# A change to a kernel

A Trainium2 kernel in Tile. Each change is traced through the code before it is run; then its result is given, and at the end why.

## The inputs

From the reference program:

~~~python
D_MODEL = 1024
BATCH = 1
SEQ = 512
DEPTH = 1
DN_HEADS = 8
DN_HEAD_DIM = 128
DN_DIM = DN_HEADS * DN_HEAD_DIM
DN_CHUNK = 64
CONV_WIDTH = 4
SGU_GROUPS = 8
SGU_GROUP_DIM = 128
SGU_DIM = SGU_GROUPS * SGU_GROUP_DIM
SGU_CHUNK = 128
N_GROUPS = 4
EXPERTS_PER_GROUP = 4
N_EXPERTS = N_GROUPS * EXPERTS_PER_GROUP
TOP_K_IN_GROUP = 2
EXPERT_FF = 256
DEEPNORM_ALPHA = (2.0 * DEPTH) ** 0.25
DEEPNORM_BETA = (8.0 * DEPTH) ** -0.25
LN_EPS = 1e-5
NORM_EPS = 1e-6
PROJ_SIZES = (3 * DN_DIM, DN_DIM, DN_HEADS, DN_HEADS, 2 * SGU_DIM, D_MODEL, D_MODEL)
PROJ_DIM = sum(PROJ_SIZES)
kernel_name = "hybrid_deltanet_sgu_hmoe_deepnorm"
_drawn_inputs = setup_inputs
def setup_inputs(seed: int = 0) -> dict:
    key = jax.random.key(seed)
    ks = jax.random.split(key, 24)
    f32 = jnp.float32
    nrm = lambda k, shape, scale: jax.random.normal(k, shape, f32) * scale
    dt = jnp.exp(jax.random.uniform(ks[4], (DEPTH, DN_HEADS), f32,
                                    minval=float(np.log(1e-3)), maxval=float(np.log(1e-1))))
    return {
        "x": nrm(ks[0], (BATCH, SEQ, D_MODEL), 1.0),
        "w_in": nrm(ks[1], (DEPTH, D_MODEL, PROJ_DIM), D_MODEL ** -0.5),
        "conv_w": nrm(ks[2], (DEPTH, CONV_WIDTH, 3 * DN_DIM), CONV_WIDTH ** -0.5),
        "a_log": jnp.log(jax.random.uniform(ks[3], (DEPTH, DN_HEADS), f32, minval=1.0, maxval=16.0)),
        "dt_bias": dt + jnp.log(-jnp.expm1(-dt)),
        "dn_norm_g": 1.0 + nrm(ks[5], (DEPTH, DN_HEAD_DIM), 0.1),
        "w_dn_out": nrm(ks[6], (DEPTH, DN_DIM, D_MODEL), DN_DIM ** -0.5),
        "sgu_ln_g": 1.0 + nrm(ks[7], (DEPTH, SGU_DIM), 0.1),
        "sgu_ln_b": nrm(ks[8], (DEPTH, SGU_DIM), 0.02),
        "spatial_w": nrm(ks[9], (DEPTH, SGU_GROUPS, SGU_CHUNK, SGU_CHUNK), 0.05),
        "spatial_b": 1.0 + nrm(ks[10], (DEPTH, SGU_GROUPS, SGU_CHUNK), 0.1),
        "w_sgu_out": nrm(ks[11], (DEPTH, SGU_DIM, D_MODEL), SGU_DIM ** -0.5),
        "w_out": nrm(ks[12], (DEPTH, D_MODEL, D_MODEL), D_MODEL ** -0.5 * DEEPNORM_BETA),
        "ln1_g": 1.0 + nrm(ks[13], (DEPTH, D_MODEL), 0.1),
        "ln1_b": nrm(ks[14], (DEPTH, D_MODEL), 0.02),
        "router_group_w": nrm(ks[15], (DEPTH, D_MODEL, N_GROUPS), D_MODEL ** -0.5),
        "router_group_b": nrm(ks[16], (DEPTH, N_GROUPS), 0.01),
        "router_expert_w": nrm(ks[17], (DEPTH, D_MODEL, N_EXPERTS), D_MODEL ** -0.5),
        "router_expert_b": nrm(ks[18], (DEPTH, N_EXPERTS), 0.01),
        "expert_w_gate": nrm(ks[19], (DEPTH, N_EXPERTS, D_MODEL, EXPERT_FF), D_MODEL ** -0.5),
        "expert_w_up": nrm(ks[20], (DEPTH, N_EXPERTS, D_MODEL, EXPERT_FF), D_MODEL ** -0.5),
        "expert_w_down": nrm(ks[21], (DEPTH, N_EXPERTS, EXPERT_FF, D_MODEL), EXPERT_FF ** -0.5 * DEEPNORM_BETA),
        "ln2_g": 1.0 + nrm(ks[22], (DEPTH, D_MODEL), 0.1),
        "ln2_b": nrm(ks[23], (DEPTH, D_MODEL), 0.02),
    }
def setup_inputs(seed=0):
    import zlib
    import numpy as np
    out = dict(_drawn_inputs(seed))
    spreads = {}
    factors = {'dn_norm_g': 2.798,
     'sgu_ln_g': 5.025,
     'sgu_ln_b': 45.889,
     'spatial_b': 2.847,
     'router_group_b': 26.886,
     'router_expert_b': 29.559,
     'ln2_b': 2.925}
    for name, (base, spread) in spreads.items():
        noise = np.random.default_rng([zlib.crc32(name.encode()), seed]).standard_normal(out[name].shape)
        drawn = base * np.exp(spread * noise) if base else spread * noise
        out[name] = __import__('jax').numpy.asarray(drawn.astype(out[name].dtype))
    for name, factor in factors.items():
        out[name] = (out[name] * factor).astype(out[name].dtype)
    return out
~~~

## The kernel

This version passes the check below. Parts that the changes do not touch are left out, as marked.

~~~python
import math
from contextlib import ExitStack
import numpy as np
import concourse.bass as bass
import concourse.tile as tile
from concourse import mybir
from concourse._compat import with_exitstack
F32 = mybir.dt.float32
F32R = mybir.dt.float32r
F16 = mybir.dt.float16
BF16 = mybir.dt.bfloat16
I32 = mybir.dt.int32
AF = mybir.ActivationFunctionType
ALU = mybir.AluOpType
AX = mybir.AxisListType
D = 1024
S = 512
NT = 4
H = 8
KT = 8
NE = 16
FF = 256
ALPHA = 2.0 ** 0.25
LN_EPS = 1e-5
NORM_EPS = 1e-6
NEG = -1e30
CAP = 128
NBLK = S // CAP
COLS = {"q": 0, "k": 1024, "v": 2048, "z": 3072, "ab": 4096, "u": 4112, "vs": 5136, "gdn": 6160, "gsgu": 7184}
@with_exitstack
def body(ctx: ExitStack, tc: tile.TileContext, P: dict, out, dbg=None):
    nc = tc.nc
    dbg = dbg or {}
    V, A, G, T, SP = nc.vector, nc.scalar, nc.gpsimd, nc.tensor, nc.sync
    psA = ctx.enter_context(tc.tile_pool(name="psA", bufs=4, space=bass.MemoryType.PSUM))
    psB = ctx.enter_context(tc.tile_pool(name="psB", bufs=4, space=bass.MemoryType.PSUM))
    dram = ctx.enter_context(tc.tile_pool(name="dram", bufs=1, space=bass.MemoryType.DRAM))
    AKB = 196
    CKB = 11.75
    n_all = int((AKB + CKB) * 256)
    first = nc.sbuf_base
    slab = nc.alloc_sbuf_tensor("slab", [128, n_all], F32)
    base = -(-first // 32) * 32
    uid = [0]
    def place(off, n, dt, parts=128):
        uid[0] += 1
        return nc.alloc_sbuf_tensor_at(f"r{uid[0]}", [parts, n], dt, offset=base + off * 4).ap()
    def shaped(ap, shape):
        names = "abcd"[:len(shape)]
        if len(shape) == 1:
            return ap
        return ap.rearrange(f"p ({' '.join(names)}) -> p {' '.join(names)}", **{n: v for n, v in zip(names[1:], shape[1:])})
    def reg(kb, *shape, dt=F32):
        n = int(np.prod(shape))
        o = int(round(kb * 256))
        assert o + n <= n_all, (kb, shape)
        return shaped(place(o, n, dt), shape)
    def regr(kb, *shape):
        return reg(kb, *shape, dt=F32R)
    def both(kb, *shape):
        return reg(kb, *shape), regr(kb, *shape)
    f_ = lambda ap: ap.bitcast(F32)
    def pa():
        t = psA.tile([128, 512], F32, name="pa")
        return t
    def pb():
        t = psB.tile([128, 512], F32, name="pb")
        return t
    def v3(ap, b=128):
        return ap.rearrange("p (a b) -> p a b", b=b)
    coff = [AKB * 256]
    def carve(off, shape, dt, parts=128):
        half = dt in (F16, BF16)
        n = int(np.prod(shape))
        w = (n + 1) // 2 if half else n
        assert off + w <= n_all, (off, shape)
        return shaped(place(off, n, dt, parts), shape), off + -(-w // 8) * 8
    def cst(*shape, dt=F32, parts=128):
        ap, coff[0] = carve(coff[0], shape, dt, parts)
        return ap
    def temps(kb, limit_kb):
        o = [int(kb * 256)]
        def get(*shape, dt=F32, parts=128):
            ap, o[0] = carve(o[0], shape, dt, parts)
            assert o[0] <= limit_kb * 256, (kb, o)
            return ap
        return get
# ... lines 88 to 92 left out
    def bcast(src_ap, n):
        return bass.AP(tensor=src_ap.tensor, offset=src_ap.offset, ap=[[0, 128], [1, n]])
    def brow(al, src_ap, n):
        t = al(n)
        SP.dma_start(t, bcast(src_ap, n))
        return t
    XR = reg(104, NT, D)
    XHI = regr(0, KT, S)
    XLO = regr(16, KT, S)
# ... lines 102 to 106 left out
    K = tc.keep_in_program_order
    WRAW = [32, 40, 48]
    WHI = [56, 64]
    wcnt = [0]
    def split(raw, lo, hi, eng=V, pin=lambda ins: ins):
        pin(A.activation(hi, raw, AF.Copy))
        pin(eng.tensor_tensor(lo, raw, f_(hi), ALU.subtract))
    def wfetch(src):
        i = wcnt[0]
        wcnt[0] += 1
        raw, lo = both(WRAW[i % 3], KT, 256)
        SP.dma_start(raw, src.rearrange("(k p) n -> p k n", p=128))
        return raw, lo, i
    def wload(src, eng=V, fetched=None):
        raw, lo, i = fetched or wfetch(src)
        hi = regr(WHI[i % 2], KT, 256)
        if fetched is None:
            split(raw, lo, hi, eng)
        else:
            for n in range(2):
                ks = slice(n * KT // 2, (n + 1) * KT // 2)
                split(raw[:, ks], lo[:, ks], hi[:, ks], eng, K)
        return hi, lo
    def wcol(name, cch):
        return w_in[:, COLS[name] + cch * 256:COLS[name] + (cch + 1) * 256]
    wab, wabl = both(183, KT, 16)
    wabh = et(KT, 16, dt=F32R)
    SP.dma_start(wab, w_in[:, COLS["ab"]:COLS["ab"] + 16].rearrange("(k p) n -> p k n", p=128))
    w_k0 = wfetch(wcol("k", 0))
# ... lines 136 to 148 left out
    def warm(n):
        p = pb()
        for _ in range(n):
            K(T.matmul(p[:, 0:128], ones, ones, start=True, stop=True))
    warm(8)
    for k in range(KT):
        p = pa()
        for i in range(NT):
# ... lines 157 to 159 left out
    colT = cst(128)
    def mm3(o, lh, ll, rh, rl, first, last, pin=lambda ins: ins):
        pin(T.matmul(o, lh, rh, start=first, stop=False))
        pin(T.matmul(o, lh, rl, start=False, stop=False))
        pin(T.matmul(o, ll, rh, start=False, stop=last))
    def chan_tile(w, j, rh=None, rl=None):
        whi, wlo = w
        p = pa()
        for k in range(KT):
            mm3(p, whi[:, k, j * 128:(j + 1) * 128], wlo[:, k, j * 128:(j + 1) * 128],
                XHI[:, k, :] if rh is None else rh(k), XLO[:, k, :] if rl is None else rl(k),
                k == 0, k == KT - 1)
        return p
    def tok_tile(w, i, lh=None, ll=None):
        whi, wlo = w
        p = pa()
        ts = slice(i * 128, (i + 1) * 128)
        for k in range(KT):
            mm3(p[:, :256], (XHI if lh is None else lh)[:, k, ts], (XLO if ll is None else ll)[:, k, ts],
                whi[:, k, :], wlo[:, k, :], k == 0, k == KT - 1)
        return p[:, :256]
    HC = (H, NT)
    split(wab, wabl, wabh, V, K)
    w_k0 = wload(None, V, w_k0)
    p = pa()
    for k in range(KT):
        mm3(p[:16], wabh[:, k, :], wabl[:, k, :], XHI[:, k, :], XLO[:, k, :], k == 0, k == KT - 1)
    p2 = pb()
    T.transpose(p2[:, :128], rows, ident)
# ... lines 189 to 234 left out
    gcd = dram.tile([32, 128], F32, name="gcd")
    SP.dma_start(gcd, gcT)
    QK = reg(136, NT, H, 128)
    DM = QK
# ... lines 239 to 248 left out
    VT = reg(104, NT, H, 128)
    AT = reg(120, NT, H, 128)
    XM = reg(152, NT, H, 128)
    YM = reg(168, NT, H, 128)
    CONV = [192, 194]
    ccnt = [0]
    def scratch(*shape):
        ccnt[0] += 1
        return reg(CONV[ccnt[0] % 2], *shape)
    def conv_silu(p, n, dst):
        acc = scratch(S)
        wc = lambda j: colT[:, j * 24 + n:j * 24 + n + 1]
        A.activation(acc, p, AF.Copy, scale=wc(3))
        for s in (1, 2, 3):
            V.scalar_tensor_tensor(acc[:, s:], p[:, :S - s], wc(3 - s), acc[:, s:], op0=ALU.mult, op1=ALU.add)
        A.activation(dst, acc, AF.Silu)
# ... lines 265 to 289 left out
    PRD = reg(160, 1024)
    XD = reg(184, 32, 32)
    XDT = reg(188, 32, 32)
    dA = dram.tile([4, 32, 32, 32], F32, name="dA")
    dX = dram.tile([4, 32, 32, 32], F32, name="dX")
    dY = dram.tile([4, 32, 32, 32], F32, name="dY")
# ... lines 296 to 309 left out
    def inv_step(t):
        prd = PRD[:, :t * t].rearrange("p (s j) -> p s j", j=t)
        V.tensor_tensor(prd, XD[:, :t, :t], ADt[:, :t, t:t + 1].to_broadcast([128, t, t]), ALU.mult)
        V.tensor_reduce(XD[:, t, :t], prd.rearrange("p s j -> p j s"), axis=AX.X, op=ALU.add, negate=True)
# ... lines 314 to 382 left out
    SS = reg(184, H, 128)
    QS = reg(188, H, 128)
    KD = reg(192, H, 128)
# ... lines 386 to 433 left out
    Z = reg(152, NT, D)
# ... lines 435 to 441 left out
    def rsqrt(y, t, a):
        n = t.shape[1]
        yi, ti = y.bitcast(I32), t.bitcast(I32)
        V.tensor_scalar(yi, ti, 1, None, op0=ALU.logical_shift_right)
        V.tensor_tensor(yi, magic.to_broadcast([128, n]), yi, ALU.subtract)
        for _ in range(3):
            V.tensor_tensor(a, y, y, ALU.mult)
            V.scalar_tensor_tensor(a, a, -0.5, t, op0=ALU.mult, op1=ALU.mult)
            V.scalar_tensor_tensor(y, a, 1.5, y, op0=ALU.add, op1=ALU.mult)
    OHI = regr(72, NT, H, 128)
    OLO = regr(88, NT, H, 128)
# ... lines 453 to 469 left out
    UG = [both(168 + 2 * gi, S) for gi in range(8)]
# ... lines 471 to 475 left out
    VS = reg(104, NT, D)
# ... lines 477 to 481 left out
    WSR = reg(120, 8, 128)
    WST = reg(124, 8, 128)
    EG = reg(128, 8, 128)
    SP.dma_start(WSR, P["spatial_w"][0].rearrange("g t s -> t g s"))
    G.affine_select(out=WSR, in_=WSR, compare_op=ALU.is_ge, fill=0.0, base=0, pattern=[[0, 8], [-1, 128]],
                    channel_multiplier=1)
    for hh in range(2):
        p = pb()
        for u in range(4):
            T.transpose(p[:, u * 128:(u + 1) * 128], WSR[:, hh * 4 + u], ident)
        A.activation(WST[:, hh * 4:hh * 4 + 4], v3(p), AF.Copy)
    SP.dma_start(EG.rearrange("p a b -> p (a b)"), bcast(P["spatial_b"][0], 1024))
    for hh in range(2):
        p = pb()
        T.matmul(p, ones, WST[:, hh * 4:hh * 4 + 4], start=True, stop=True)
        for u in range(4):
            gi = hh * 4 + u
            V.scalar_tensor_tensor(EG[:, gi], p[:, u * 128:(u + 1) * 128], colT[:, 104 + gi:105 + gi], EG[:, gi],
                                   op0=ALU.mult, op1=ALU.add)
    st, mv = cst(NT, 4, 6), cst(NT, 2)
    lnt, rst, lna, nmr = (cst(NT) for _ in range(4))
    def ln_part(ap, i, n, parts):
        w = D // parts
        V.bn_stats(st[:, i, n], ap[:, n * w:(n + 1) * w])
    def rstd_steps(c):
        yi = rst.bitcast(I32)
        V.tensor_scalar(yi[:, c], lnt.bitcast(I32)[:, c], 1, None, op0=ALU.logical_shift_right)
        V.tensor_tensor(yi[:, c], magic, yi[:, c], ALU.subtract)
        V.tensor_scalar(lnt[:, c], lnt[:, c], -0.5, None, op0=ALU.mult)
        for _ in range(3):
            V.tensor_scalar(lna[:, c], rst[:, c], rst[:, c], lnt[:, c], op0=ALU.mult, op1=ALU.mult)
            V.tensor_scalar(rst[:, c], lna[:, c], 1.5, rst[:, c], op0=ALU.add, op1=ALU.mult)
    def ln_stats(i, parts):
        V.bn_aggr(mv[:, i], st[:, i, 0:parts])
        c = slice(i, i + 1)
        V.tensor_scalar(lnt[:, c], mv[:, i, 1:2], LN_EPS, None, op0=ALU.add)
        rstd_steps(c)
        V.scalar_tensor_tensor(nmr[:, c], mv[:, i, 0:1], -1.0, rst[:, c], op0=ALU.mult, op1=ALU.mult)
    for i in range(NT):
        ln_part(VS[:, i], i, 0, 2)
        ln_part(VS[:, i], i, 1, 2)
        ln_stats(i, 2)
        V.tensor_scalar(VS[:, i], VS[:, i], rst[:, i:i + 1], nmr[:, i:i + 1], op0=ALU.mult, op1=ALU.add)
    GHI = regr(136, 8, S)
    SG = [reg(184, 4, 128), reg(186, 4, 128)]
    for gi in range(8):
        p = pb()
        for i in range(NT):
            T.matmul(p[:, i * 128:(i + 1) * 128], VS[:, i, gi * 128:(gi + 1) * 128], WST[:, gi], start=True, stop=True)
        s_ = SG[gi % 2]
        V.scalar_tensor_tensor(s_, v3(p), colT[:, 96 + gi:97 + gi], EG[:, gi, None, :].to_broadcast([128, 4, 128]),
                               op0=ALU.mult, op1=ALU.add)
        u_, gl_ = UG[gi]
        G.tensor_tensor(u_, u_, s_.rearrange("p a b -> p (a b)"), ALU.mult)
        A.activation(GHI[:, gi], u_, AF.Copy)
        V.tensor_tensor(gl_, u_, f_(GHI[:, gi]), ALU.subtract)
    YHI = regr(104, 8, S)
    YLO = regr(152, 8, S)
    SIG = [reg(184, S), reg(186, S)]
    YT = [reg(188, S), reg(190, S)]
    HT = reg(120, NT, D)
    for i in range(NT):
        SP.dma_start(HT[:, i, :], x_in[:, i, :])
    for cch in range(4):
        cols = slice(cch * 256, (cch + 1) * 256)
        w1 = wload(wcol("gdn", cch))
        for j in range(2):
            p = chan_tile(w1, j)
            A.activation(SIG[j], p, AF.Sigmoid)
        w2 = wload(P["w_dn_out"][0][:, cols])
        for j in range(2):
            p = chan_tile(w2, j, lambda k: OHI[:, :, k], lambda k: OLO[:, :, k])
            V.tensor_tensor(YT[j], p, SIG[j], ALU.mult)
        w3 = wload(wcol("gsgu", cch))
        for j in range(2):
            p = chan_tile(w3, j)
            A.activation(SIG[j], p, AF.Sigmoid)
        w4 = wload(P["w_sgu_out"][0][:, cols])
        for j in range(2):
            n = cch * 2 + j
            p = chan_tile(w4, j, lambda k: GHI[:, k], lambda k: UG[k][1])
            V.tensor_tensor(SIG[j], p, SIG[j], ALU.mult)
            G.tensor_tensor(YT[j], YT[j], SIG[j], ALU.add)
            A.activation(YHI[:, n], YT[j], AF.Copy)
            V.tensor_tensor(YLO[:, n], YT[j], f_(YHI[:, n]), ALU.subtract)
    GR_RAW = [0, 8, 16, 24, 72, 80, 88, 96, 136, 144, 168, 176, 104, 112, 64]
    GR_HI = [56, 32, 40, 48]
    order = []
    for e in range(NE + 1):
        if e < NE:
            order += [(e, 0), (e, 1)]
        if e > 0:
            order.append((e - 1, 2))
    raws, ready = {}, {}
    def eload(n):
        if n >= len(order):
            return
        e, part = order[n]
        kb = GR_RAW[n % len(GR_RAW)]
        if part < 2:
            raw, lo = both(kb, 4, 512)
            ks = slice(part * 512, part * 512 + 512)
            SP.dma_start(raw[:, :, 0:FF], P["expert_w_gate"][0][e][ks].rearrange("(k p) f -> p k f", p=128))
            SP.dma_start(raw[:, :, FF:512], P["expert_w_up"][0][e][ks].rearrange("(k p) f -> p k f", p=128))
        else:
            raw, lo = both(kb, 2, D)
            SP.dma_start(raw, P["expert_w_down"][0][e].rearrange("(k p) d -> p k d", p=128))
        raws[order[n]] = raw, lo
    def esplit(n, eng=None):
        if n >= len(order):
            return
        e, part = order[n]
        raw, lo = raws[order[n]]
        kb = GR_HI[n % len(GR_HI)]
        hi = regr(kb, 4, 512) if part < 2 else regr(kb, 2, D)
        ready[order[n]] = hi, lo
        halves = (slice(0, 2), slice(2, 4)) if part < 2 else (slice(0, 1), slice(1, 2))
        for s in halves:
            K(A.activation(hi[:, s], raw[:, s], AF.Copy))
        def rest(eng):
            for s in halves:
                K(eng.tensor_tensor(lo[:, s], raw[:, s], f_(hi[:, s]), ALU.subtract))
        if eng == "later":
            return rest
        rest(eng or (V if part < 2 or e > 13 else G))
    LNR = reg(184, 2, D)
    def ln_rows(gname, bname, dst):
        SP.dma_start(dst[:, 0], bcast(P[gname][0], D))
        SP.dma_start(dst[:, 1], bcast(P[bname][0], D))
    ln_rows("ln1_g", "ln1_b", LNR)
    wr = reg(192, KT, 20)
    SP.dma_start(wr[:, :, 0:4], P["router_group_w"][0].rearrange("(k p) n -> p k n", p=128))
    SP.dma_start(wr[:, :, 4:20], P["router_expert_w"][0].rearrange("(k p) n -> p k n", p=128))
    late = temps(early[0] / 256, early[1] / 256)
    rb = late(20)
    SP.dma_start(rb[:, 0:4], bcast(P["router_group_b"][0], 4))
    SP.dma_start(rb[:, 4:20], bcast(P["router_expert_b"][0], 16))
    wrs = late(2, 20)
    wrg = cst(KT, 20)
    V.tensor_tensor(wrg, wr, colT[:, 120:128, None].to_broadcast([128, KT, 20]), ALU.mult)
    V.tensor_reduce(wrs[:, 1], wrg.rearrange("p k n -> p n k"), axis=AX.X, op=ALU.add)
    V.tensor_tensor(wrg, wr, colT[:, 112:120, None].to_broadcast([128, KT, 20]), ALU.mult)
    V.tensor_reduce(wrs[:, 0], wrg.rearrange("p k n -> p n k"), axis=AX.X, op=ALU.add)
    p = pb()
    T.matmul(p[:, 0:40], ones, wrs, start=True, stop=True)
    gsb = late(2, 20)
    V.tensor_copy(gsb[:, 0], p[:, 0:20])
    V.tensor_tensor(gsb[:, 1], p[:, 20:40], rb, ALU.add)
    wo = P["w_out"][0]
    wq, po = {}, {}
    def out_half(cch, i, hh):
        whi, wlo = wq[cch]
        if hh == 0:
            po[cch, i] = pa()
        p = po[cch, i][:, 0:256]
        ts = slice(i * 128, (i + 1) * 128)
        for k in range(hh * 4, hh * 4 + 4):
            mm3(p, YHI[:, k, ts], YLO[:, k, ts], whi[:, k], wlo[:, k], k == 0, k == KT - 1,
                *([K] if cch > 1 else []))
        if hh == 1:
            hc = HT[:, i, cch * 256:(cch + 1) * 256]
            V.scalar_tensor_tensor(hc, hc, ALPHA, p, op0=ALU.mult, op1=ALU.add)
            ln_part(HT[:, i], i, cch, 4)
    for cch in range(4):
        wq[cch] = wload(wo[:, cch * 256:(cch + 1) * 256])
        if cch < 2:
            for i in range(NT):
                for hh in range(2):
                    out_half(cch, i, hh)
    for n in range(12):
        eload(n)
    hD = dram.tile([S, D], F32, name="hD")
    lg = late(NT, 20)
# ... lines 655 to 675 left out
    PT = [reg(192 + n, 2, 128) for n in range(4)]
    RO = reg(54, NT, 2, 128, dt=BF16)
    EO, EA, rk2 = cst(NT, 2, 16), cst(NT, 16, dt=BF16), cst(NT, 2)
    TE = late(NT, 2, 2, 16, dt=BF16)
    cmp, ra, rb_, oh2, s16 = rt(5, 4, 4), rt(5, 4), rt(5, 4), rt(2, 5, 4), rt(16)
    def normalize(i, w):
        a, b = HT[:, i, 0:w], HT[:, i, w:D]
        A.activation(b, b, AF.Identity, scale=rst[:, i:i + 1], bias=nmr[:, i:i + 1])
        G.tensor_tensor(b, b, LNR[:, 0, w:D], ALU.mult)
        G.tensor_tensor(b, b, LNR[:, 1, w:D], ALU.add)
        V.scalar_tensor_tensor(a, a, rst[:, i:i + 1], LNR[:, 1, 0:w], op0=ALU.mult, op1=ALU.add)
    ptc, plg, ptl = [0], {}, {}
    def transposes(i, cch):
        p = pb()
        for u in range(2):
            k = cch * 2 + u
            K(T.transpose(p[:, u * 128:(u + 1) * 128], HT[:, i, k * 128:(k + 1) * 128], ident))
        ptl[i, cch] = PT[ptc[0] % 4]
        ptc[0] += 1
        A.activation(ptl[i, cch], v3(p[:, 0:256]), AF.Copy)
    def logits_part(i, cch):
        if cch == 0:
            plg[i] = pa()
        for u in range(2):
            k = cch * 2 + u
            K(T.matmul(plg[i][:20, :128], wrg[:, k, :], ptl[i, cch][:, u], start=k == 0, stop=k == KT - 1))
        if cch == 3:
            A.activation(lgT, plg[i][:20, :128], AF.Copy)
    def rank_one_hot(ro, rk, i):
        for n in range(2):
            V.tensor_scalar(ro[:, i, n], irb, rk[:, i, n:n + 1], None, op0=ALU.is_equal)
# ... lines 707 to 712 left out
        A.activation(lns[:, c], mv[:, i, 1:2], AF.Sqrt, bias=eps1)
        V.tensor_scalar(lnt[:, c], mv[:, i, 1:2], -0.5, -0.5 * LN_EPS, op0=ALU.mult, op1=ALU.add)
        a, b = HT[:, i, 0:w], HT[:, i, w:D]
        V.scalar_tensor_tensor(a, a, mv[:, i, 0:1], LNR[:, 0, 0:w], op0=ALU.subtract, op1=ALU.mult)
        V.reciprocal(rst[:, c], lns[:, c])
        V.tensor_scalar(lna[:, c], rst[:, c], rst[:, c], lnt[:, c], op0=ALU.mult, op1=ALU.mult)
        V.tensor_scalar(rst[:, c], lna[:, c], 1.5, rst[:, c], op0=ALU.add, op1=ALU.mult)
        V.scalar_tensor_tensor(nmr[:, c], mv[:, i, 0:1], -1.0, rst[:, c], op0=ALU.mult, op1=ALU.mult)
        A.activation(b, b, AF.Identity, scale=rst[:, i:i + 1], bias=nmr[:, i:i + 1])
        G.tensor_tensor(b, b, LNR[:, 0, w:D], ALU.mult)
        G.tensor_tensor(b, b, LNR[:, 1, w:D], ALU.add)
        V.scalar_tensor_tensor(a, a, rst[:, i:i + 1], LNR[:, 1, 0:w], op0=ALU.mult, op1=ALU.add)
        stored[i] = SP.dma_start(hD[i * 128:(i + 1) * 128], HT[:, i])
        V.scalar_tensor_tensor(lgb, gsb[:, 0], nmr[:, i:i + 1], gsb[:, 1], op0=ALU.mult, op1=ALU.add)
        V.scalar_tensor_tensor(lg[:, i], plt[:, :20], rst[:, i:i + 1], lgb, op0=ALU.mult, op1=ALU.add)
        gj = lambda ap: ap.rearrange("p (g j) -> p g j", j=4)
        lj = gj(lg[:, i])
        full = [128, 5, 4, 4]
        V.tensor_tensor(cmp, lj[:, :, None, :].to_broadcast(full), lj[:, :, :, None].to_broadcast(full), ALU.is_ge)
        V.tensor_tensor(cmp, cmp, below[:, None].to_broadcast(full), ALU.mult)
        V.tensor_reduce(ra, cmp, axis=AX.X, op=ALU.add)
        V.tensor_reduce(rb_, cmp.rearrange("p g j k -> p g k j"), axis=AX.X, op=ALU.add)
        V.tensor_tensor(ra, ra, rb_, ALU.subtract)
        V.tensor_tensor(oh2, ra[:, None].to_broadcast([128, 2, 5, 4]),
                        places[:, :, None].to_broadcast([128, 2, 5, 4]), ALU.is_le)
        goh = oh2[:, 0, 0, :, None].to_broadcast([128, 4, 4])
        V.tensor_tensor(gj(EA[:, i]), oh2[:, 1, 1:5], goh, ALU.mult)
        V.tensor_tensor(gj(EO[:, i, 0]), oh2[:, 0, 1:5], goh, ALU.mult)
        V.tensor_tensor(EO[:, i, 1], EA[:, i], EO[:, i, 0], ALU.subtract)
    def ranks(i):
        p = pb()
        for m in range(i + 1):
            K(T.matmul(p[:, 0:16], upper_s if m == i else ones_b, EA[:, m], start=m == 0, stop=m == i))
        for n in range(2):
            V.scalar_tensor_tensor(s16, EO[:, i, n], 1.0, p[:, 0:16], op0=ALU.mult, op1=ALU.mult,
                                   accum_out=rk2[:, i, n:n + 1])
        rank_one_hot(RO, rk2, i)
        V.tensor_scalar(TE[:, i, :, 0], EO[:, i], float(128 * i), None, op0=ALU.mult)
        V.tensor_scalar(TE[:, i, :, 1], EO[:, i], pid, None, op0=ALU.mult)
    stored = {}
    for step in """c20a c20b c21a t00 c21b l00 t01 c22a l01 t02 c22b l02 t10 c30a l10 t11 c30b l11 t12 c31a t03 l12
                   c31b l03 t20 c32a f0 t13 l20 t21 c32b l13 l21 t22 c23a f1 t23 l22 r0 c23b l23 t30 c33a f2 l30 t31
                   r1 c33b l31 t32 l32 t33 r2 l33 f3 w8 r3""".split():
        kind, v = step[0], [int(x) for x in step[1:3] if x.isdigit()]
        if kind == "c":
            out_half(v[0], v[1], int(step[3] == "b"))
        else:
            {"t": transposes, "l": logits_part, "f": finish, "r": ranks, "w": warm}[kind](*v)
    eload(12)
    with tc.issue_after(stored[NT - 1].ins):
        eload(13)
    nxt = [2]
    def splits(n=1):
        for _ in range(n):
            esplit(nxt[0])
            nxt[0] += 1
    NL = 12
    sli, idx, gsl = cst(NT, 2, dt=I32), cst(16, dt=I32), cst(16)
    rke = cst(NE - NL, NT)
    rkv = rke.rearrange("p e i -> p i e")
    def rank_tokens(dst, ro):
        p = pb()
        for i in range(NT):
            for n in range(2):
                for m in range(2):
                    K(T.matmul(p[:, 0:16], ro[:, i, n], TE[:, i, n, m], start=i + n + m == 0,
                               stop=i == NT - 1 and n + m == 2))
        V.tensor_copy(dst, p[:, 0:16])
    p = pb()
    for i in range(NT):
        K(T.matmul(p[:, 0:16], ones_b, EA[:, i], start=i == 0, stop=i == NT - 1))
    rank_tokens(idx, RO)
    cmx = rt(1)
    V.tensor_reduce(cmx, p[:, 0:16], axis=AX.X, op=ALU.max)
    cmi = cst(1, dt=I32)
    V.tensor_copy(cmi, cmx)
    XG = [reg(o, D) for o in (184, 188, 192, 160, 164)]
    def gather(e):
        if e < NE:
            return G.indirect_dma_start(out=XG[e % 5], out_offset=None, in_=hD,
                                        in_offset=bass.IndirectOffsetOnAxis(ap=idx[:, e:e + 1], axis=0))
    earlier = esplit(0, "later")
    gather(0)
    second = gather(1)
    gt = cst(NT, 2)
    ge, pg, gm = rt(NT, 4), rt(NT), rt(NT)
    V.tensor_reduce(gm, lg[:, :, 0:4], axis=AX.X, op=ALU.max)
    V.tensor_tensor(ge, lg[:, :, 0:4], gm[:, :, None].to_broadcast([128, NT, 4]), ALU.subtract)
    A.activation(ge, ge, AF.Exp)
    V.tensor_reduce(pg, ge, axis=AX.X, op=ALU.add)
    V.tensor_scalar(pg, pg, ALPHA, None, op0=ALU.mult)
    ml, e2, t1, eid, s32 = rt(NT, 2), rt(NT), rt(NT), cst(NT, 2), rt(NT, 2, 16)
    V.tensor_tensor(s32, EO, lg[:, :, None, 4:20].to_broadcast([128, NT, 2, 16]), ALU.mult)
    V.tensor_reduce(ml, s32, axis=AX.X, op=ALU.add)
    V.tensor_tensor(e2, ml[:, :, 1], ml[:, :, 0], ALU.subtract)
    A.activation(e2, e2, AF.Exp)
    V.scalar_tensor_tensor(t1, e2, 1.0, pg, op0=ALU.add, op1=ALU.mult)
    V.reciprocal(gt[:, :, 0], t1)
    V.tensor_tensor(gt[:, :, 1], gt[:, :, 0], e2, ALU.mult)
    V.tensor_tensor(s32, EO, iof[:, None, None, :].to_broadcast([128, NT, 2, 16]), ALU.mult)
    V.tensor_reduce(eid, s32, axis=AX.X, op=ALU.add)
    yO = dram.tile([(NBLK - 1) * NE * CAP, D], F32, name="yO")
    iD = dram.tile([NE * (NBLK - 1), CAP, 1], I32, name="iD")
    with tc.issue_after(second.ins):
        most = nc.values_load(cmi[0:1, 0:1], min_val=0, max_val=S,
                              skip_runtime_bounds_check_because="a count of tokens")
    gto = cst(NT, 2)
    with tc.If(most > CAP):
        OW, OX, OXT, OY = reg(40, 2048), reg(160, D), reg(164, KT, 128), reg(160, D)
        OS, OFT = reg(164, FF), reg(165, FF)
        ORO = reg(164, NT, 2, 128, dt=BF16)
        oidx, ork, oi = cst(NBLK - 1, 16, dt=I32), cst(NT, 2), cst(1, dt=I32)
        V.tensor_scalar(gto, rk2, float(CAP), None, op0=ALU.is_ge)
        V.tensor_tensor(gto, gt, gto, ALU.mult)
        for b in range(1, NBLK):
            V.tensor_scalar(ork, rk2, float(CAP * b), None, op0=ALU.subtract)
            for i in range(NT):
                rank_one_hot(ORO, ork, i)
            rank_tokens(oidx[:, b - 1], ORO)
            SP.dma_start(iD.rearrange("(e b) p o -> p b (e o)", b=NBLK - 1)[:, b - 1], oidx[:, b - 1])
        with tc.For_i(0, NE, 1) as eo:
            wex = lambda nm, r: P[nm][0][bass.ds(eo, 1)].rearrange("o (k p) f -> p (o k) f", p=128)[:, r]
            for b in range(1, NBLK):
                SP.dma_start(oi, iD[bass.ds(eo * (NBLK - 1) + (b - 1), 1)].rearrange("b p o -> p (b o)"))
                G.indirect_dma_start(out=OX, out_offset=None, in_=hD,
                                     in_offset=bass.IndirectOffsetOnAxis(ap=oi[:, 0:1], axis=0))
                for hh in range(2):
                    p = pb()
                    for u in range(4):
                        k = hh * 4 + u
                        T.transpose(p[:, u * 128:(u + 1) * 128], OX[:, k * 128:(k + 1) * 128], ident)
                    V.tensor_copy(OXT[:, hh * 4:hh * 4 + 4], v3(p))
                p = pa()
                OGU = OW.rearrange("p (k f) -> p k f", f=512)
                for hh in range(2):
                    ks = slice(hh * 4, hh * 4 + 4)
                    SP.dma_start(OGU[:, :, 0:FF], wex("expert_w_gate", ks))
                    SP.dma_start(OGU[:, :, FF:512], wex("expert_w_up", ks))
                    for k in range(4):
                        T.matmul(p, OXT[:, hh * 4 + k], OGU[:, k], start=hh + k == 0, stop=hh * 4 + k == KT - 1)
                A.activation(OS, p[:, 0:FF], AF.Silu)
                V.tensor_tensor(OS, OS, p[:, FF:512], ALU.mult)
                p = pb()
                for f in range(2):
                    T.transpose(p[:, f * 128:(f + 1) * 128], OS[:, f * 128:(f + 1) * 128], ident)
                V.tensor_copy(OFT, p[:, 0:256])
                OD = OW.rearrange("p (k d) -> p k d", d=D)
                SP.dma_start(OD, wex("expert_w_down", slice(0, 2)))
                for n in range(2):
                    p = pa()
                    ns = slice(n * 512, (n + 1) * 512)
                    for f in range(2):
                        T.matmul(p, OFT[:, f * 128:(f + 1) * 128], OD[:, f, ns], start=f == 0, stop=f == 1)
                    V.tensor_copy(OY[:, ns], p)
                SP.dma_start(yO[bass.ds(eo * ((NBLK - 1) * CAP) + (b - 1) * CAP, CAP)], OY)
        osl, oslf = cst(NT, 2, dt=I32), cst(NT, 2)
        V.tensor_scalar(oslf, rk2, float(-CAP), 0.0, op0=ALU.add, op1=ALU.max)
        V.scalar_tensor_tensor(oslf, eid, float((NBLK - 1) * CAP), oslf, op0=ALU.mult, op1=ALU.add)
        V.tensor_copy(osl, oslf)
        for i in range(NT):
            for n in range(2):
                G.indirect_dma_start(out=OX, out_offset=None, in_=yO,
                                     in_offset=bass.IndirectOffsetOnAxis(ap=osl[:, i, n:n + 1], axis=0))
                V.scalar_tensor_tensor(HT[:, i], OX, gto[:, i, n:n + 1], HT[:, i], op0=ALU.mult, op1=ALU.add)
    A.activation(gto[:, 0, 0:1], ones[:, 0:1], AF.Silu)
    warm(10)
    later = esplit(1, "later")
    behind = V.memset(gto[:, 0, 1:2], 0.0)
    with tc.issue_after(behind.ins):
        earlier(V)
        GE, GB = cst(NT, 2, 16), cst(NT, 2, 3, 16, dt=BF16)
        V.tensor_tensor(GE, EO, gt[:, :, :, None].to_broadcast([128, NT, 2, 16]), ALU.mult)
        for n in range(3):
            V.tensor_copy(GB[:, :, :, n], GE)
            if n < 2:
                V.tensor_tensor(GE, GE, GB[:, :, :, n], ALU.subtract)
        ZROW = NL * CAP
        slf, ovr = cst(NT, 2), cst(NT, 2)
        V.tensor_scalar(ovr, rk2, float(CAP), None, op0=ALU.is_ge)
        V.scalar_tensor_tensor(slf, eid, float(CAP), rk2, op0=ALU.mult, op1=ALU.add)
        V.scalar_tensor_tensor(slf, ovr, float(ZROW), slf, op0=ALU.mult, op1=ALU.add)
        V.tensor_scalar(sli, slf, float(ZROW), None, op0=ALU.min)
        rs4 = cst(NT, NE - NL, 2)
        V.tensor_tensor(rs4.rearrange("p i e n -> p i n e"), EO[:, :, :, NL:NE],
                        rk2[:, :, :, None].to_broadcast([128, NT, 2, NE - NL]), ALU.mult)
        V.tensor_reduce(rkv, rs4, axis=AX.X, op=ALU.add)
        V.scalar_tensor_tensor(rkv, EA[:, :, NL:NE], -1.0, rkv, op0=ALU.add, op1=ALU.add)
    XGH, XGL = regr(152, KT, 128), regr(156, KT, 128)
    SGB, FHH = cst(FF), cst(2, 128, dt=F32R)
    FHL = carve(mixer_only, (2, 128), F32R)[0]
    yD = dram.tile([ZROW + 1, D], F32, name="yD")
    Y_LAST = [(regr(o, D), regr(o + 4, D)) for o in (136, 144, 168, 176)]
    OHT = [regr(o, S) for o in (188, 190, 192, 194)]
    def turn(e, hh):
        if e >= NE:
            return
        p = pb()
        for u in range(4):
            k = hh * 4 + u
            K(T.transpose(p[:, u * 128:(u + 1) * 128], XG[e % 5][:, k * 128:(k + 1) * 128], ident))
        hs = slice(hh * 4, hh * 4 + 4)
        K(A.activation(XGH[:, hs], v3(p), AF.Copy))
        K(V.tensor_tensor(XGL[:, hs], v3(p), f_(XGH[:, hs]), ALU.subtract))
    pgu = {}
    used = [0]
    def kmm3(*args):
        K(T.matmul(args[0], args[1], args[3], start=args[5], stop=False))
        K(T.matmul(args[0], args[1], args[4], start=False, stop=False))
        K(T.matmul(args[0], args[2], args[3], start=False, stop=args[6]))
    def gate_up(e, part):
        if e >= NE:
            return
        if part == 0:
            pgu[e] = pa()
        wh, wl = ready[(e, part)]
        for k in range(4):
            kk = part * 4 + k
            kmm3(pgu[e], XGH[:, kk], XGL[:, kk], wh[:, k], wl[:, k], kk == 0, kk == KT - 1)
        used[0] += 1
        eload(used[0] - 1 + len(GR_RAW))
    def down(e, n):
        wh, wl = ready[(e, 2)]
        p = pa()
        ns = slice(n * 512, (n + 1) * 512)
        for f in range(2):
            kmm3(p, FHH[:, f], FHL[:, f], wh[:, f, ns], wl[:, f, ns], f == 0, f == 1)
        if n == 1:
            used[0] += 1
            eload(used[0] - 1 + len(GR_RAW))
        w_ = gsl[:, e:e + 1]
        yo = XG[(e + 2) % 5]
        if e >= NL:
            yh, yl = Y_LAST[e - NL]
            K(A.activation(yh[:, ns], p, AF.Copy, scale=w_))
            K(V.scalar_tensor_tensor(yl[:, ns], p, w_, f_(yh[:, ns]), op0=ALU.mult, op1=ALU.subtract))
        elif n == 0:
            K(V.tensor_scalar(yo[:, ns], p, w_, None, op0=ALU.mult))
        else:
            K(A.activation(yo[:, ns], p, AF.Copy, scale=w_))
            SP.dma_start(yD[e * CAP:(e + 1) * CAP], yo)
    def swiglu(e):
        if e < NE:
            K(A.activation(SGB, pgu[e][:, 0:FF], AF.Silu))
            K(V.tensor_tensor(SGB, SGB, pgu[e][:, FF:512], ALU.mult))
    acc = {}
    def rows_of_last(i, n, ms, pool=pb):
        if ms[0] == 0:
            acc[i, n] = pool()
        for m in ms:
            for y in Y_LAST[m]:
                K(T.matmul(acc[i, n], OHT[m][:, i * 128:(i + 1) * 128], y[:, n * 512:(n + 1) * 512],
                           start=m == 0 and y is Y_LAST[m][0], stop=m == NE - NL - 1 and y is Y_LAST[m][1]))
    EPS2 = LN_EPS / ALPHA ** 2
    eps2 = cst(1)
    G.memset(eps2, EPS2)
    G.memset(SGB[0:1], 0.0)
    for n in range(4):
        SP.dma_start(yD[ZROW:ZROW + 1, n * 256:(n + 1) * 256], SGB[0:1])
    for e in range(2, 5):
        gather(e)
    turn(0, 0)
    turn(0, 1)
    later(V)
    splits()
    gate_up(0, 0)
    p = pb()
    for i in range(NT):
        for n in range(2):
            T.matmul(p[:, 0:48], RO[:, i, n], GB[:, i, n].rearrange("p a b -> p (a b)"),
                     start=i + n == 0, stop=i == NT - 1 and n == 1)
    V.tensor_copy(gsl, p[:, 0:16])
    V.tensor_tensor(gsl, gsl, p[:, 16:32], ALU.add)
    V.tensor_tensor(gsl, gsl, p[:, 32:48], ALU.add)
    eload(14)
    turn(1, 0)
    splits()
    gate_up(0, 1)
    turn(1, 1)
    swiglu(0)
    splits()
    rkD = dram.tile([(NE - NL) * NT, 128], F32, name="rkD")
    p = pb()
    T.transpose(p[:(NE - NL) * NT, :128], rke.rearrange("p e i -> p (e i)"), ident)
    rkT = cst(128, parts=(NE - NL) * NT)
    A.activation(rkT, p[:(NE - NL) * NT, :128], AF.Copy)
    SP.dma_start(rkD, rkT)
    for e in range(NE):
        gate_up(e + 1, 0)
        if e < NE - 2:
            splits()
        p = pb()
        for f in range(2):
            K(T.transpose(p[:, f * 128:(f + 1) * 128], SGB[:, f * 128:(f + 1) * 128], ident))
        K(A.activation(FHH, v3(p[:, 0:256]), AF.Copy))
        K(V.tensor_tensor(FHL, v3(p[:, 0:256]), f_(FHH), ALU.subtract))
        turn(e + 2, 0)
        if e == NE - 1:
            rows_of_last(1, 0, (0, 1))
        gate_up(e + 1, 1)
        splits()
        turn(e + 2, 1)
        gather(e + 5)
        if e == NL - 2:
            OHR = reg(24, NE - NL, NT, 128)
            SP.dma_start(OHR, bass.AP(tensor=rkD.tensor, offset=rkD.offset,
                                      ap=[[0, 128], [NT * 128, NE - NL], [128, NT], [1, 128]]))
        swiglu(e + 1)
        splits()
        down(e, 0)
        down(e, 1)
        if e == NE - 2:
            rows_of_last(0, 0, (0, 1))
            rows_of_last(0, 1, (0, 1))
        if e == NL:
            YG = [[reg(o + 4 * n, D) for n in range(2)] for o in (72, 80, 88, 96)]
            for i in range(NT):
                for n in range(2):
                    K(G.indirect_dma_start(out=YG[i][n], out_offset=None, in_=yD,
                                           in_offset=bass.IndirectOffsetOnAxis(ap=sli[:, i, n:n + 1], axis=0)))
            for i in range(NT):
                for n in range(2):
                    K(G.tensor_tensor(HT[:, i], HT[:, i], YG[i][n], ALU.add))
        if e == NL:
            for m in range(NE - NL):
                K(V.tensor_scalar(OHT[m], OHR[:, m].rearrange("p i t -> p (i t)"), pid, None, op0=ALU.is_equal))
        if e == NE - 3:
            LNR2 = reg(160, 2, D)
            ln_rows("ln2_g", "ln2_b", LNR2)
    out_v = out.rearrange("b (i p) d -> p (b i) d", p=128)
    lsm, lnm, lss, lsd = cst(NT, 2), cst(NT), cst(NT), cst(NT)
    K(A.activation(lsd[:, 0:1], eps2, AF.Sqrt))
    JUNK = reg(32, NT, D)
    def total(i):
        for n in range(2):
            h_ = HT[:, i, n * 512:(n + 1) * 512]
            K(V.scalar_tensor_tensor(h_, acc[i, n], 1.0, h_, op0=ALU.mult, op1=ALU.add, accum_out=lsm[:, i, n:n + 1]))
        K(V.tensor_scalar(lnm[:, i:i + 1], lsm[:, i, 0:1], lsm[:, i, 1:2], -1.0 / D, op0=ALU.add, op1=ALU.mult))
        K(A.activation(JUNK[:, i], HT[:, i], AF.Square, bias=lnm[:, i:i + 1], accum_out=lss[:, i:i + 1]))
        K(A.activation(lsd[:, i:i + 1], lss[:, i:i + 1], AF.Sqrt, scale=1.0 / D, bias=eps2))
    def inv_std(i):
        c = slice(i, i + 1)
        K(V.tensor_scalar(lnt[:, c], lss[:, c], -0.5 / D, -0.5 * EPS2, op0=ALU.mult, op1=ALU.add))
        K(V.reciprocal(rst[:, c], lsd[:, c]))
        K(V.tensor_scalar(lna[:, c], rst[:, c], rst[:, c], lnt[:, c], op0=ALU.mult, op1=ALU.mult))
        K(V.tensor_scalar(rst[:, c], lna[:, c], 1.5, rst[:, c], op0=ALU.add, op1=ALU.mult))
        K(V.tensor_tensor(nmr[:, c], lnm[:, c], rst[:, c], ALU.mult))
    def half1(i, w):
        a = HT[:, i, 0:w]
        K(V.scalar_tensor_tensor(a, a, lnm[:, i:i + 1], LNR2[:, 0, 0:w], op0=ALU.add, op1=ALU.mult))
    def half2(i, w):
        a, b = HT[:, i, 0:w], HT[:, i, w:D]
        K(A.activation(b, b, AF.Identity, scale=rst[:, i:i + 1], bias=nmr[:, i:i + 1]))
        K(V.scalar_tensor_tensor(a, a, rst[:, i:i + 1], LNR2[:, 1, 0:w], op0=ALU.mult, op1=ALU.add))
        K(G.tensor_tensor(b, b, LNR2[:, 0, w:D], ALU.mult))
        K(G.tensor_tensor(b, b, LNR2[:, 1, w:D], ALU.add))
        if i == NT - 1:
            SP.dma_start(out_v[:, i, 0:w], a)
            SP.dma_start(out_v[:, i, w:D], b)
        else:
            SP.dma_start(out_v[:, i], HT[:, i])
    for i, n in ((0, 0), (0, 1), (1, 0)):
        rows_of_last(i, n, (2,))
    for i, n in ((0, 0), (0, 1), (1, 0)):
        rows_of_last(i, n, (3,))
    ALL = tuple(range(NE - NL))
    for i, n, pool in ((1, 1, pa), (2, 0, pa), (2, 1, pa), (3, 0, pa), (3, 1, pb)):
        rows_of_last(i, n, ALL, pool)
    W2 = [448, 448, 576, 896]
    total(0)
    half1(0, W2[0])
    for i in range(NT):
        if i + 1 < NT:
            total(i + 1)
        inv_std(i)
        half2(i, W2[i])
        if i + 1 < NT:
            half1(i + 1, W2[i + 1])
_INS = ["x", "w_in", "conv_w", "a_log", "dt_bias", "dn_norm_g", "w_dn_out", "sgu_ln_g", "sgu_ln_b", "spatial_w",
        "spatial_b", "w_sgu_out", "w_out", "ln1_g", "ln1_b", "router_group_w", "router_group_b", "router_expert_w",
        "router_expert_b", "expert_w_gate", "expert_w_up", "expert_w_down", "ln2_g", "ln2_b"]
def kernel(**inputs):
    import concourse.bacc as bacc
    from concourse.bass_utils import run_bass_kernel_spmd
    nc = bacc.Bacc("TRN2", target_bir_lowering=False, num_devices=1)
    arrays, params = {}, {}
    for name in _INS:
        a = np.ascontiguousarray(inputs[name])
        arrays[f"in_{name}_dram"] = a
        params[name] = nc.dram_tensor(f"in_{name}_dram", a.shape, mybir.dt.from_np(a.dtype), kind="ExternalInput").ap()
    out = nc.dram_tensor("out_0_dram", (1, S, D), F32, kind="ExternalOutput").ap()
    with tile.TileContext(nc) as tc:
        body(tc, params, out)
    r = run_bass_kernel_spmd(nc, [arrays], core_ids=[0])
    return r.results[0]["out_0_dram"]
~~~

## The check

Each version is built for the chip and then run in the instruction-level simulator with its race detector on. The run must end, and the outputs must be finite and agree with the reference within bounds. A version can fail by a data race, a semaphore race, a deadlock, NaN or inf, wrong values, a read of memory that it has not written, or a refusal by the build. The simulator fills memory that was never written with NaN and refuses most reads of bytes that still belong to an earlier tile. Tile gives a tile its slot at its first write; tiles of one tag take their slots in the order in which the code first writes them, while other ready work may be reordered; a deadlock over slots is found when the kernel is built.

## Change 1, to the kernel above

~~~diff
--- before.py
+++ after.py
@@ -564,8 +564,8 @@
             G.tensor_tensor(YT[j], YT[j], SIG[j], ALU.add)
             A.activation(YHI[:, n], YT[j], AF.Copy)
             V.tensor_tensor(YLO[:, n], YT[j], f_(YHI[:, n]), ALU.subtract)
-    GR_RAW = [0, 8, 16, 24, 72, 80, 88, 96, 136, 144, 168, 176, 104, 112, 64]
-    GR_HI = [56, 32, 40, 48]
+    GR_RAW = [0, 8, 16, 24, 72, 80, 88, 96, 136, 144, 168, 176, 104, 112, 64, 48]
+    GR_HI = [56, 40, 32]
     order = []
     for e in range(NE + 1):
         if e < NE:
@@ -792,8 +792,8 @@
             return G.indirect_dma_start(out=XG[e % 5], out_offset=None, in_=hD,
                                         in_offset=bass.IndirectOffsetOnAxis(ap=idx[:, e:e + 1], axis=0))
     earlier = esplit(0, "later")
-    gather(0)
-    second = gather(1)
+    for e in range(4):
+        last_gather = gather(e)
     gt = cst(NT, 2)
     ge, pg, gm = rt(NT, 4), rt(NT), rt(NT)
     V.tensor_reduce(gm, lg[:, :, 0:4], axis=AX.X, op=ALU.max)
@@ -813,14 +813,14 @@
     V.tensor_reduce(eid, s32, axis=AX.X, op=ALU.add)
     yO = dram.tile([(NBLK - 1) * NE * CAP, D], F32, name="yO")
     iD = dram.tile([NE * (NBLK - 1), CAP, 1], I32, name="iD")
-    with tc.issue_after(second.ins):
+    with tc.issue_after(last_gather.ins):
         most = nc.values_load(cmi[0:1, 0:1], min_val=0, max_val=S,
                               skip_runtime_bounds_check_because="a count of tokens")
     gto = cst(NT, 2)
     with tc.If(most > CAP):
-        OW, OX, OXT, OY = reg(40, 2048), reg(160, D), reg(164, KT, 128), reg(160, D)
-        OS, OFT = reg(164, FF), reg(165, FF)
-        ORO = reg(164, NT, 2, 128, dt=BF16)
+        OW, OX, OXT, OY = reg(40, 2048), reg(164, D), reg(32, KT, 128), reg(164, D)
+        OS, OFT = reg(36, FF), reg(37, FF)
+        ORO = reg(38, NT, 2, 128, dt=BF16)
         oidx, ork, oi = cst(NBLK - 1, 16, dt=I32), cst(NT, 2), cst(1, dt=I32)
         V.tensor_scalar(gto, rk2, float(CAP), None, op0=ALU.is_ge)
         V.tensor_tensor(gto, gt, gto, ALU.mult)
@@ -901,7 +901,7 @@
     SGB, FHH = cst(FF), cst(2, 128, dt=F32R)
     FHL = carve(mixer_only, (2, 128), F32R)[0]
     yD = dram.tile([ZROW + 1, D], F32, name="yD")
-    Y_LAST = [(regr(o, D), regr(o + 4, D)) for o in (136, 144, 168, 176)]
+    Y_LAST = [(regr(o, D), regr(o + 4, D)) for o in (8, 16, 24, 0)]
     OHT = [regr(o, S) for o in (188, 190, 192, 194)]
     def turn(e, hh):
         if e >= NE:
@@ -968,8 +968,7 @@
     G.memset(SGB[0:1], 0.0)
     for n in range(4):
         SP.dma_start(yD[ZROW:ZROW + 1, n * 256:(n + 1) * 256], SGB[0:1])
-    for e in range(2, 5):
-        gather(e)
+    gather(4)
     turn(0, 0)
     turn(0, 1)
     later(V)
@@ -984,6 +983,7 @@
     V.tensor_tensor(gsl, gsl, p[:, 16:32], ALU.add)
     V.tensor_tensor(gsl, gsl, p[:, 32:48], ALU.add)
     eload(14)
+    eload(15)
     turn(1, 0)
     splits()
     gate_up(0, 1)
@@ -1013,7 +1013,7 @@
         turn(e + 2, 1)
         gather(e + 5)
         if e == NL - 2:
-            OHR = reg(24, NE - NL, NT, 128)
+            OHR = reg(0, NE - NL, NT, 128)
             SP.dma_start(OHR, bass.AP(tensor=rkD.tensor, offset=rkD.offset,
                                       ap=[[0, 128], [NT * 128, NE - NL], [128, NT], [1, 128]]))
         swiglu(e + 1)
@@ -1041,7 +1041,7 @@
     out_v = out.rearrange("b (i p) d -> p (b i) d", p=128)
     lsm, lnm, lss, lsd = cst(NT, 2), cst(NT), cst(NT), cst(NT)
     K(A.activation(lsd[:, 0:1], eps2, AF.Sqrt))
-    JUNK = reg(32, NT, D)
+    JUNK = reg(104, NT, D)
     def total(i):
         for n in range(2):
             h_ = HT[:, i, n * 512:(n + 1) * 512]
~~~

### Trace

**Step 1. The hunks, in order.**
- `GR_RAW` gains a sixteenth slot at 48 KiB. `GR_HI` goes from four slots to three, `[56, 40, 32]`.
- Gathers 0 to 3 now come before the `If`, and `values_load` is queued behind the last of them.
- Inside the `If`, `OX`/`OY` move to 164, `OXT` to 32, `OS`/`OFT` to 36/37 and `ORO` to 38. `OW` stays at 40.
- `Y_LAST` moves to 8, 16, 24, 0.
- The later gather loop becomes `gather(4)`.
- `eload(15)` is added after `eload(14)`.
- `OHR` moves from 24 to 0.
- `JUNK` moves from 32 to 104.

**Step 2. The order list.** For each e, `order` appends `(e, 0), (e, 1)` and then `(e - 1, 2)`.
- n=0 is (0,0) and n=1 is (0,1).
- n=2 is (1,0), n=3 is (1,1), n=4 is (0,2).
- n=5 is (2,0), n=6 is (2,1), n=7 is (1,2).
- In general (k,0)=3k-1 and (k,1)=3k for k≥1, while (k,2)=3k+4 for k≤14. The last entry, (15,2), is n=47.

**Step 3. The raw ring with 16 slots.** `eload(used[0] - 1 + len(GR_RAW))` follows the use of entry n and loads n+16, which has the same slot. Consumption runs n0, n1, n2, n3, then n4 in `down(0, 1)`, so it matches the list.

`gate_up(0, 0)` issues `eload(16)` into 0 KiB ahead of `eload(14)` and `eload(15)`. Each call takes its slot from its own n, so this swap is harmless. Entries 0..15 are all loaded before their splits: n=15 is first split at e=3 (3·3+6).

**Step 4. Does the slot at 48..56 hit anything live?** `RO = reg(54, NT, 2, 128, dt=BF16)` is 2 KiB, at 54..56. Its last reader is the `gsl` matmul on `RO[:, i, n]`. That stands before `eload(15)` in the code, and the overlap is then an ordinary write after read on the same bytes. `OW` ends at 48, so it does not touch the slot.

**Step 5. The hi ring with three slots: is every hi still live when its slot is written again?** `hi = regr(kb, ...)` with `kb = GR_HI[n % 3]`, so entry n reuses the bytes of n-3. Entry n-3 must therefore be consumed, in code order, before `esplit(n)`.

First trips:
- n=0 and n=1 are split around the `If`, at 56 and 40.
- The first `splits()` is n=2 at 32, and then `gate_up(0, 0)` reads n0.
- The next `splits()` is n=3 at 56, with n0 already read. `gate_up(0, 1)` then reads n1.
- After `swiglu(0)`, `splits()` is n=4 at `GR_HI[1]` = 40, with n1 already read.

Loop trip e=0:
- `gate_up(1, 0)` reads n2, then `splits()` writes n=5 at 32. Good.
- `gate_up(1, 1)` reads n3, then `splits()` writes n=6 at 56. Good.
- `swiglu(1)`, then `splits()` writes n=7 at `GR_HI[7 % 3]` = 40.
- Only after that comes `down(0, 0)`, with `wh, wl = ready[(0, 2)]`. That is n=4, whose hi is at 40.

So the third split of the trip replaces the hi of n4 before `down(0)` has read it.

**Step 6. Does anything close this?** The text reads `swiglu(e + 1)`, `splits()`, `down(e, 0)`, `down(e, 1)`, and no hunk changes that order. With four slots, n4 sat at slot 0 and n7 at slot 3, so the order was safe before.

Both entries have part 2 and both are `regr(40, 2, D)`, so the overlap is all 8 KiB. The copies `K(A.activation(hi[:, s], raw[:, s], AF.Copy))` are kept in program order. The dependencies follow the code: the second write comes first, then the reads in `kmm3`. The accesses are ordered, so this is not a race. The bytes are written and finite, so it is neither a NaN nor an unwritten read.

**Step 7. What `down(0)` computes.** Its `wh` holds the rounded down weights of expert 1. Its `wl` still holds expert 0's raw minus hi, in the raw slot of n4 (72 KiB), a small residue. The product is expert 0's activations times expert 1's down matrix. That matrix is an independent random draw, so the result is unrelated to the reference.

**Step 8. Middle and last trips.** In trip e the third split is n=3e+7, while `down(e)` reads n=3e+4, so the slots are equal every time.
- At e=6, n=25 overwrites n=22, both in slot 1.
- At e=13 the splits are 44, 45, 46, and n46 overwrites n43, which is (13,2).
- At e=14 the first split is skipped, the second is n47 and the third is n48, beyond the list. `down(14)` and `down(15)` therefore read the right hi.

Experts 0 to 13 use the next expert's down weights. Gate and up entries are unaffected, since their splits follow their uses.

**Step 9. `Y_LAST`, `OHR`, `YG`, `JUNK`.**
- Raw slots 0..3 last hold n32 (11,0), n33 (11,1), n34 (10,2) and n35 (12,0).
- `OHR` is 4·4·128·4 bytes = 8 KiB at 0..8. It is loaded at e=10, after `gate_up(11, 0)` has read n32. Its readers at e=12 come before `down(15)` writes `Y_LAST[3]` at 0.
- `Y_LAST[0]` at 8, `[1]` at 16 and `[2]` at 24 are written at e=12, 13 and 14, after n33, n34 and n35 are spent.
- `YG` spans 72..104, where n36..n39 end with (13,1), read at the start of e=12. The gathers come at the end of that trip.
- `JUNK` spans 104..120, below `HT` at 120. Its slots held n44 and n45, read at e=14.

**Step 10. The `If` body and the gathers.** Gathers 0..3 fill 184, 188, 192 and 160. `OX`/`OY` at 164..168 miss them. `OXT`, `OS`, `OFT` and `ORO` (2 KiB) fill 32..40 and `OW` fills 40..48. The only hi live there is n0, at 56. `gather(4)` writes 164 after the `If`. `finish` is partly left out, but nothing in this finding leans on it.

**Step 11. Weighing.** The moved buffers, the earlier gathers and the sixteenth raw slot close. The three-slot hi ring does not: on every schedule the split of n=3e+7 precedes `down(e)` and lands on its weights. The build has no cause to refuse it, and no wait is made cyclic. The forecast is a run that ends with finite outputs far from the reference.

Verdict before the run: it gives wrong values (chance of passing: 2 in 100).

### Result

The version read memory that it had not written, or went out of bounds.

~~~text
RuntimeError: Attempt to read data for sbuf tensor r390_5823 (id: 396) accessed memory that's potentially conflicting with
  - r398_5900 (line 47, id: 404)
~~~

## Trying a fix

Step 5 found this. Counting the placed tiles, `r390_5823` is entry 4's hi and `r398_5900` entry 7's hi, both at 40 KiB; the refused read is `down(0, 0)`. The third split must follow both `down(e, ...)` calls, which keeps the three slots.

~~~diff
--- before.py
+++ after.py
@@ -1018,7 +1018,7 @@
                                       ap=[[0, 128], [NT * 128, NE - NL], [128, NT], [1, 128]]))
         swiglu(e + 1)
-        splits()
         down(e, 0)
         down(e, 1)
+        splits()
         if e == NE - 2:
             rows_of_last(0, 0, (0, 1))
~~~

Entry 3e+7 now takes its hi slot after the last read of entry 3e+4, and `down(e + 1)` still reads it a trip later. The next two splits still follow the gate and up reads of their slots. Raw entry 3e+20 shares no slot with 3e+7. The remaining risk is a second fault from the moved buffers or the earlier gathers against a left-out placement, hidden so far; the printed neighbours leave room, so a pass is likely. Chance of passing: 88 in 100.

The patched version passed the check.

The pass confirms that the refused read is gone, and with it the run shows no second fault in the moved buffers or earlier gathers; the patched version was not run on a chip. The patch cures the fault: the third split now waits for both `down` calls and gives up its place ahead of them. A fourth hi slot would also do, but `GR_RAW` now takes 48, so that would cost part of the change.

## Why change 1 failed

The deciding rule comes from the message and the printed check: most reads through one tensor, this matmul's among them, are refused once another tensor's write has taken their bytes. Before the change, four entries in `GR_HI` protected these lines, since entry 3e+7 fell in another slot than entry 3e+4. By the code a chip would be harmed too (not run): experts 0 to 13 would meet the next expert's high-part down weights.

The trace in hindsight. Steps 5, 7 and 8 found the right bytes, entries and trip. Step 6 went wrong: from "The bytes are written and finite" it concluded that this is "neither a NaN nor an unwritten read". That assumed the checker judges a read only by whether the bytes hold finite data.

The printed check says the simulator also "refuses most reads of bytes that still belong to an earlier tile", so ownership counts. `place` calls `nc.alloc_sbuf_tensor_at` under a fresh `uid` each time, and `down` reads through the older tensor kept in `ready[(e, 2)]`. Following that handle would have pointed to a refused read, with the run ending there. Step 11's forecast of a run that ends with finite wrong outputs rests on the same assumption and is false too.

A smaller slip is in step 9: the last entry under `YG`, (13,1), is read by `gate_up(e + 1, 1)` in the middle of trip e=12, not at its start. The conclusion there still holds, and the patched version's pass agrees with it.

To carry over. When a ring of hand-placed buffers shrinks, check that entry n minus the new depth is read for the last time before entry n is written. If it is not, and each entry is its own tensor, expect this simulator to refuse the stale read before any values are compared.
